# Two-layer modulated transformer encoder with three attention branches and gated feed-forward

A Trainium2 kernel in Tile, and a series of changes to it. Each change is traced through the code, then its result is given.

The kernel turns every weight product except those with `ada_w` into a list of items, each holding up to two 128-row weight blocks loaded by the sync queue and split into a high and a low float32r part for three matmuls per block and token half. A driver loop walks the list, runs token half 0 of an item and, from item 12 on, token half 1 four items later, or sooner where an item in `flush` comes first, and counts these as steps. Functions given to `later` run at a set step, and functions given to `at` run before the steps of a set item; attention, modulation and table building are interleaved this way. Intermediate tiles share a few tags, such as `s4` with twelve slots, `tm` with six and the PSUM tag `tp` with three. Dependencies between engines and the release of slots are derived from the order of tile accesses in the code.

## The inputs

The reference program's inputs, by name, type and shape:

~~~text
x: float32 [1, 256, 1024]
c: float32 [1, 1024]
ada_w: float32 [2, 1024, 6144]
ada_b: float32 [2, 6144]
norm_mix_g: float32 [2, 1024]
norm_ffn_g: float32 [2, 1024]
w_in: float32 [2, 1024, 5024]
na_rpb: float32 [2, 4, 15, 31]
mla_q_norm_g: float32 [2, 256]
mla_kv_norm_g: float32 [2, 128]
mla_w_uq: float32 [2, 256, 384]
mla_w_ukv: float32 [2, 128, 512]
gqa_q_norm_g: float32 [2, 64]
gqa_k_norm_g: float32 [2, 64]
w_br_na: float32 [2, 256, 1024]
w_br_mla: float32 [2, 256, 1024]
w_br_gqa: float32 [2, 512, 1024]
w_out: float32 [2, 1024, 1024]
ffn_w_gate_up: float32 [2, 1024, 5632]
ffn_w_down: float32 [2, 2816, 1024]
final_norm_g: float32 [1024]
~~~

## The kernel

This version passes the check below.

~~~python
from contextlib import ExitStack
import numpy as np
import concourse.bass as bass
import concourse.tile as tile
from concourse import mybir
from concourse._compat import with_exitstack
F32 = mybir.dt.float32
F32R = mybir.dt.float32r
AF = mybir.ActivationFunctionType
ALU = mybir.AluOpType
AX = mybir.AxisListType
P = 128
L = 2
S = 256
D = 1024
NT = S // P
KC = D // P
W = 64
EPS = 1e-6
NEG = -3.0e38
FF = 2816
FFC = FF // P
LAG = 4
DC = 9
DEF = 8
DH = 10
DM = 4
DG = 4
DN = 4
@with_exitstack
def encoder_kernel(ctx: ExitStack, tc: tile.TileContext, x, consts, cols, rows, ada_b, rpb, ada_w, w_in,
                   w_uq, w_ukv, w_na, w_mla, w_gqa, w_out, w_gu, w_dn, fng, out):
    nc = tc.nc
    cpool = ctx.enter_context(tc.tile_pool(name="cpool", bufs=1))
    act = ctx.enter_context(tc.tile_pool(name="act", bufs=2))
    rawp = ctx.enter_context(tc.tile_pool(name="rawp", bufs=5))
    spl = ctx.enter_context(tc.tile_pool(name="spl", bufs=7))
    s4p = ctx.enter_context(tc.tile_pool(name="s4p", bufs=12))
    s2p = ctx.enter_context(tc.tile_pool(name="s2p", bufs=2))
    tmp = ctx.enter_context(tc.tile_pool(name="tmp", bufs=6))
    ppl = ctx.enter_context(tc.tile_pool(name="ppl", bufs=6))
    modp = ctx.enter_context(tc.tile_pool(name="modp", bufs=2))
    smp = ctx.enter_context(tc.tile_pool(name="smp", bufs=4))
    psmm = ctx.enter_context(tc.tile_pool(name="psmm", bufs=4, space=bass.MemoryType.PSUM))
    pstp = ctx.enter_context(tc.tile_pool(name="pstp", bufs=3, space=bass.MemoryType.PSUM))
    pso = ctx.enter_context(tc.tile_pool(name="pso", bufs=1, space=bass.MemoryType.PSUM))
    uid = [0]
    def nm(s):
        uid[0] += 1
        return f"{s}_{uid[0]}"
    def t4(shape, dtype=F32):
        return s4p.tile(shape, dtype, tag="s4", name=nm("s4"))
    def t2(shape, dtype=F32):
        return tmp.tile(shape, dtype, tag="tm", name=nm("tm"))
    def sm(n):
        return smp.tile([P, n], F32, tag=f"sm{n}", name=nm("sm"))
    def tpb():
        return pstp.tile([P, 512], F32, tag="tp", name=nm("tp"))
    x_sb = cpool.tile([P, NT, D], F32, name="x_sb")
    NCOL = cols.shape[1]
    cols_sb = cpool.tile([P, NCOL], F32, name="cols_sb")
    nc.sync.dma_start(cols_sb, cols)
    for t in range(NT):
        nc.sync.dma_start(x_sb[:, t, :], x[t * P:(t + 1) * P, :])
    NCON = consts.shape[1]
    con = cpool.tile([P, NCON], F32, name="con")
    nc.sync.dma_start(con, consts)
    o = 0
    axC = con[:, o:o + 128].rearrange("p (t d) -> p t d", t=NT); o += 128
    axS = con[:, o:o + 128].rearrange("p (t d) -> p t d", t=NT); o += 128
    mlC = con[:, o:o + 64].rearrange("p (t d) -> p t d", t=NT); o += 64
    mlS = con[:, o:o + 64].rearrange("p (t d) -> p t d", t=NT); o += 64
    mask = con[:, o:o + 64]; o += 64
    ident = con[:, o:o + P]; o += P
    ones = cpool.tile([P, 1], F32, name="ones")
    nc.vector.memset(ones, 1.0)
    zero1 = cpool.tile([P, 1], F32, name="zero1")
    nc.vector.memset(zero1, 0.0)
    ones1 = cpool.tile([P, 2], F32R, name="ones1")
    nc.vector.tensor_copy(ones1, ones.to_broadcast([P, 2]))
    onesr = ones1[:, 0:1].to_broadcast([P, P])
    nhalf = cpool.tile([P, 8], F32, name="nhalf")
    nc.vector.memset(nhalf, -0.5)
    sc = cpool.tile([P, KC], F32, name="sc")
    nc.scalar.activation(sc, cols_sb[:, 0:KC], AF.Silu)
    def colp(l, kind, j0, n):
        base = KC + l * 64 + {"b": 0, "gm": 48, "gf": 56}[kind]
        return cols_sb[:, base + j0: base + j0 + n]
    def rstd_of(ms, n):
        r = sm(n)
        nc.gpsimd.tensor_tensor(out=r, in0=ms, in1=nhalf[:, 0:n], op=ALU.pow)
        return r
    mods = {}
    def col_mod(l, m, j0, n, acc):
        if (l, m) not in mods:
            mods[(l, m)] = modp.tile([P, KC], F32, tag=f"c{m}", name=nm("cm"))
        dst = mods[(l, m)][:, j0:j0 + n]
        ps = tpb()
        pv = ps.rearrange("p (j q) -> p j q", j=4)
        for j in range(n):
            nc.tensor.transpose(pv[:, j, :], acc[:, j * P:(j + 1) * P], ident)
        red = sm(4)[:, 0:n]
        nc.vector.tensor_reduce(out=red, in_=pv[:, 0:n, :], op=ALU.add, axis=AX.X)
        bcol = colp(l, "b", m * KC + j0, n)
        if m in (1, 4):
            r2 = sm(4)[:, 0:n]
            nc.vector.tensor_tensor(out=r2, in0=red, in1=bcol, op=ALU.add)
            g = colp(l, "gm" if m == 1 else "gf", j0, n)
            nc.vector.scalar_tensor_tensor(out=dst, in0=r2, scalar=1.0, in1=g, op0=ALU.add, op1=ALU.mult)
        else:
            nc.vector.tensor_tensor(out=dst, in0=red, in1=bcol, op=ALU.add)
    def ada_acc(acc, raw, kc0, nk):
        for j in range(nk):
            kc = kc0 + j
            if kc == 0:
                nc.vector.tensor_scalar_mul(acc, raw[:, j, :], sc[:, 0:1])
            else:
                nc.vector.scalar_tensor_tensor(out=acc, in0=raw[:, j, :], scalar=sc[:, kc:kc + 1], in1=acc,
                                               op0=ALU.mult, op1=ALU.add)
    def ada_units(l, m, hf, row):
        st = {}
        def unit(u):
            def go():
                if u == 0:
                    st["acc"] = modp.tile([P, 512], F32, tag="acc", name=nm("acc"))
                raw = rawp.tile([P, 2, 512], F32, tag="raw", name=nm("raw"))
                c0 = m * D + hf * 512
                nc.sync.dma_start(raw, ada_w[l, u * 256:(u + 1) * 256, c0:c0 + 512].rearrange("(k p) n -> p k n", p=P))
                ada_acc(st["acc"], raw, 2 * u, 2)
                if u == 3:
                    fin()
            return go
        def fin():
            acc = st["acc"]
            if not row:
                later(DG, lambda: col_mod(l, m, hf * 4, 4, acc))
                return
            if hf == 0:
                mods[(l, m)] = modp.tile([P, D], F32, tag="G", name=nm("G"), bufs=1)
            bb = t2([P, 512])
            c0 = m * D + hf * 512
            nc.sync.dma_start(bb, ada_b[l, c0:c0 + 512].partition_broadcast(P))
            ah, al = t2([P, 512], F32R), t2([P, 512], F32R)
            split_to(ah, al, acc)
            def b_():
                ps = tpb()
                nc.tensor.matmul(ps, onesr, ah, start=True, stop=False)
                nc.tensor.matmul(ps, onesr, al, start=False, stop=True)
                nc.vector.tensor_tensor(out=mods[(l, m)][:, hf * 512:(hf + 1) * 512], in0=ps, in1=bb, op=ALU.add)
            later(DG, b_)
        return [unit(u) for u in range(4)]
    def act_tiles():
        return (act.tile([P, KC, S], F32R, tag="hi", name=nm("hi")),
                act.tile([P, KC, S], F32R, tag="lo", name=nm("lo")))
    def split_to(hi_ap, lo_ap, src):
        nc.scalar.copy(hi_ap, src)
        nc.vector.tensor_tensor(out=lo_ap, in0=src, in1=hi_ap.bitcast(F32), op=ALU.subtract)
    def sumsq(t, hf, ss):
        junk = t2([P, 512])
        nc.scalar.activation(junk, x_sb[:, t, hf * 512:(hf + 1) * 512], AF.Square, scale=1.0 / 32.0,
                             accum_out=ss[:, hf:hf + 1])
    def x_rstd(t, ss):
        ms = sm(1)
        nc.gpsimd.tensor_scalar(out=ms, in0=ss[:, 0:1], scalar1=ss[:, 1:2], scalar2=EPS, op0=ALU.add, op1=ALU.add)
        return rstd_of(ms, 1)
    def x_scaled(t, r, hf):
        xs = t2([P, 512])
        nc.vector.tensor_scalar_mul(xs, x_sb[:, t, hf * 512:(hf + 1) * 512], r)
        return xs
    def transposed(xs):
        ps = tpb()
        pv = ps.rearrange("p (j q) -> p j q", j=4)
        for j in range(4):
            nc.tensor.transpose(pv[:, j, :], xs[:, j * P:(j + 1) * P], ident)
        return pv
    def modulate(t, kc0, n, xT, A, B, hT):
        full = t2([P, 512])
        fv = full.rearrange("p (j q) -> p j q", j=4)
        for j in range(n + 1):
            if j < n:
                kc = kc0 + j
                nc.scalar.activation(fv[:, j, :], xT[:, j, :], AF.Identity, scale=A[:, kc:kc + 1], bias=B[:, kc:kc + 1])
            if j >= 1:
                kc = kc0 + j - 1
                split_to(hT[0][:, kc, t * P:(t + 1) * P], hT[1][:, kc, t * P:(t + 1) * P], fv[:, j - 1, :])
    def norm(t, ss, A, B, hT):
        r = x_rstd(t, ss)
        xs = [x_scaled(t, r, hf) for hf in range(2)]
        def b_():
            for hf in range(2):
                modulate(t, hf * 4, 4, transposed(xs[hf]), A, B, hT)
        later(DN, b_)
    items = []
    state = {}
    def add(srcs, nk, n, mm, post=None, pre=()):
        items.append(dict(srcs=srcs, nk=nk, n=n, mm=mm, post=post, pre=list(pre)))
        return items[-1]
    def load_split(it):
        nk, n = it["nk"], it["n"]
        raw = rawp.tile([P, 2, 512], F32, tag="raw", name=nm("raw"))
        c = 0
        for src in it["srcs"]:
            w = src.shape[1]
            nc.sync.dma_start(raw[:, 0:nk, c:c + w], src.rearrange("(k p) n -> p k n", p=P))
            c += w
        hi = spl.tile([P, 2, 512], F32R, tag="whi", name=nm("whi"))
        lo = spl.tile([P, 2, 512], F32R, tag="wlo", name=nm("wlo"))
        split_to(hi[:, 0:nk, 0:n], lo[:, 0:nk, 0:n], raw[:, 0:nk, 0:n])
        it["w"] = (hi, lo)
    def group(units_src, nkc, n, lhs, post, bank=None):
        ps = {}
        nu = (nkc + 1) // 2
        for u in range(nu):
            nk = min(2, nkc - 2 * u)
            def mm(t, it, u=u, nk=nk):
                if u == 0:
                    ps[t] = bank(t) if bank else psmm.tile([P, 512], F32, tag="mm", name=nm("mm"))
                hi, lo = it["w"]
                for n_, (part, w) in enumerate(((0, hi), (0, lo), (1, hi))):
                    for j in range(nk):
                        kc = 2 * u + j
                        nc.tensor.matmul(ps[t][:, 0:n], lhs(t, part, kc), w[:, j, 0:n], start=(kc == 0 and n_ == 0),
                                         stop=(kc == nkc - 1 and n_ == 2))
            pf = None
            if u == nu - 1:
                pf = lambda t: post(t, ps[t])
            add(units_src(u), nk, n, mm, pf)
    def lhs_of(T, off=0):
        return lambda t, part, kc: T[part][:, off + kc, t * P:(t + 1) * P]
    def kslice(w2d, c0, n):
        return lambda u: [w2d[u * 256:(u + 1) * 256, c0:c0 + n]]
    side = {}
    flush = set()
    cur = [0]
    deferred = []
    def later(k, fn):
        deferred.append((cur[0] + k, fn))
    def run_due(now):
        due = [f for d, f in deferred if d <= now]
        deferred[:] = [(d, f) for d, f in deferred if d > now]
        for f in due:
            f()
    def at(i, fn):
        side.setdefault(i, []).append(fn)
    ssn = {}
    def new_ss(key):
        ssn[key] = {t: smp.tile([P, 2], F32, tag="ss", name=nm("ss")) for t in range(NT)}
        return ssn[key]
    def layer(l):
        st = state.setdefault(l, {})
        if "hT" not in st:
            st["hT"] = None
        i0 = len(items)
        def params():
            rw = cpool.tile([P, 384], F32, tag="rw", name=nm("rw"))
            nc.sync.dma_start(rw, rows[l, 0:384].partition_broadcast(P))
            st["rw"] = rw
            gg = t2([P, 128])
            nc.sync.dma_start(gg, rows[l, 384:512].partition_broadcast(P))
            for nme, g0 in (("q", 0), ("k", 64)):
                gC = cpool.tile([P, NT, 64], F32, tag=f"gC{nme}", name=nm("gC"))
                gS = cpool.tile([P, NT, 64], F32, tag=f"gS{nme}", name=nm("gS"))
                g = gg[:, g0:g0 + 64]
                nc.vector.tensor_tensor(out=gC, in0=axC, in1=g.unsqueeze(1).to_broadcast([P, NT, 64]), op=ALU.mult)
                gSv = gS.rearrange("p t (a b i) -> p t a b i", a=2, b=2)
                axv = axS.rearrange("p t (a b i) -> p t a b i", a=2, b=2)
                gv = g.rearrange("p (a b i) -> p a b i", a=2, b=2)
                for t in range(NT):
                    for b in range(2):
                        nc.vector.tensor_tensor(out=gSv[:, t, :, b, :], in0=axv[:, t, :, b, :], in1=gv[:, :, 1 - b, :],
                                                op=ALU.mult)
                st["gC" + nme], st["gS" + nme] = gC, gS
            st["kpe"] = cpool.tile([P, NT, 32], F32, tag="kpe", name=nm("kpe"))
            st["rq"] = cpool.tile([P, NT, 8], F32, tag="rq", name=nm("rq"))
        def na_bias():
            st["bias"] = []
            st["hk"] = []
            for t in range(NT):
                hk = t4([P, 16, W])
                for r in range(2):
                    base = rpb[l, 2 * t + r]
                    src = bass.AP(tensor=base.tensor, offset=base.offset, ap=[[1, W], [127, 16], [1, W]])
                    nc.sync.dma_start(hk[r * W:(r + 1) * W], src)
                st["hk"].append(hk)
        def na_mask():
            for t in range(NT):
                hk, b = st["hk"][t], t4([P, 16, W])
                rev = bass.AP(tensor=hk.tensor, offset=hk.offset + W - 1, ap=[list(hk.ap[0]), [W, 16], [-1, W]])
                for h in range(4):
                    nc.vector.tensor_tensor(out=b[:, 4 * h:4 * h + 4, :], in0=rev[:, 4 * h:4 * h + 4, :],
                                            in1=mask.unsqueeze(1).to_broadcast([P, 4, W]), op=ALU.add)
                st["bias"].append(b)
        def lazy(key, shape):
            if key not in st:
                st[key] = t4(shape)
            return st[key]
        win = w_in[l]
        def post_g1(t, ps):
            c = t2([P, 416])
            nc.scalar.copy(c, ps[:, 0:416])
            junk = t2([P, 512])
            s = sm(2)
            nc.scalar.activation(junk[:, 0:256], c[:, 0:256], AF.Square, scale=1.0 / 16.0, accum_out=s[:, 0:1])
            nc.scalar.activation(junk[:, 256:384], c[:, 256:384], AF.Square, scale=float(128.0 ** -0.5),
                                 accum_out=s[:, 1:2])
            ms = sm(2)
            rw = st["rw"]
            cn = t2([P, 384])
            with tc.high_priority():
                nc.vector.tensor_scalar_add(ms, s, EPS)
                r = rstd_of(ms, 2)
                nc.vector.scalar_tensor_tensor(out=cn[:, 0:256], in0=c[:, 0:256], scalar=r[:, 0:1], in1=rw[:, 0:256],
                                               op0=ALU.mult, op1=ALU.mult)
                nc.vector.scalar_tensor_tensor(out=cn[:, 256:384], in0=c[:, 256:384], scalar=r[:, 1:2],
                                               in1=rw[:, 256:384], op0=ALU.mult, op1=ALU.mult)
            def b_():
                tpt = tpb()
                tv = tpt.rearrange("p (j q) -> p j q", j=4)
                for j in range(3):
                    nc.tensor.transpose(tv[:, j, :], cn[:, j * P:(j + 1) * P], ident)
                cT = t4([P, 2, 3, P], F32R)
                st.setdefault("cT", {})[t] = cT
                with tc.high_priority():
                    split_to(cT[:, 0], cT[:, 1], tv[:, 0:3, :])
                kr = c[:, 384:416]
                kpe = st["kpe"][:, t, :]
                ab = t2([P, 2, 32])
                a, b = ab[:, 0], ab[:, 1]
                nc.vector.tensor_tensor(out=a, in0=kr, in1=mlC[:, t, :], op=ALU.mult)
                for h in range(2):
                    nc.vector.tensor_tensor(out=b[:, h * 16:(h + 1) * 16], in0=kr[:, (1 - h) * 16:(2 - h) * 16],
                                            in1=mlS[:, t, h * 16:(h + 1) * 16], op=ALU.mult)
                nc.vector.tensor_tensor(out=kpe, in0=a, in1=b, op=ALU.add)
            later(DC, b_)
        def post_ga(t, ps):
            q = t2([P, 512])
            nc.scalar.copy(q, ps)
            def b_():
                tpt = tpb()
                tv = tpt.rearrange("p (j q) -> p j q", j=4)
                for j in range(4):
                    nc.tensor.transpose(tv[:, j, :], q[:, j * P:(j + 1) * P], ident)
                nc.scalar.copy(lazy("qkT", [P, 4, S])[:, :, t * P:(t + 1) * P], tv)
            later(DEF, b_)
        def rope64(dst, tmpv, xin, C, Sg, H):
            xv = xin.rearrange("p (h d) -> p h d", h=H)
            nc.vector.tensor_tensor(out=dst.rearrange("p (h d) -> p h d", h=H), in0=xv,
                                    in1=C.unsqueeze(1).to_broadcast([P, H, 64]), op=ALU.mult)
            x5 = xin.rearrange("p (h a b i) -> p h a b i", h=H, a=2, b=2)
            t5 = tmpv.rearrange("p (h a b i) -> p h a b i", h=H, a=2, b=2)
            s4 = Sg.rearrange("p (a b i) -> p a b i", a=2, b=2)
            for b in range(2):
                nc.vector.tensor_tensor(out=t5[:, :, :, b, :], in0=x5[:, :, :, 1 - b, :],
                                        in1=s4[:, :, b, :].unsqueeze(1).to_broadcast([P, H, 2, 16]), op=ALU.mult)
            nc.vector.tensor_tensor(out=dst, in0=dst, in1=tmpv, op=ALU.add)
        def post_gc(t, ps):
            g = lazy("gcv", [P, NT, 512])[:, t, :]
            nc.scalar.copy(g, ps)
            k = g[:, 256:384]
            junk = t2([P, 512])
            nc.scalar.activation(junk[:, 0:128], k, AF.Square, scale=0.125)
            ssk = sm(2)
            nc.vector.tensor_reduce(out=ssk, in_=junk[:, 0:128].rearrange("p (h d) -> p h d", h=2), op=ALU.add, axis=AX.X)
            ms = sm(2)
            nc.vector.tensor_scalar_add(ms, ssk, EPS)
            r = rstd_of(ms, 2)
            rt = t2([P, 512])
            rope64(rt[:, 0:128], rt[:, 128:256], k, st["gCk"][:, t, :], st["gSk"][:, t, :], 2)
            kd = rt[:, 256:512].rearrange("p (h u d) -> p h u d", h=2, u=2)
            for u in range(2):
                nc.vector.tensor_tensor(out=kd[:, :, u, :], in0=rt[:, 0:128].rearrange("p (h d) -> p h d", h=2),
                                        in1=r.unsqueeze(2).to_broadcast([P, 2, 64]), op=ALU.mult)
            def b_():
                tpt = tpb()
                tv = tpt.rearrange("p (j q) -> p j q", j=4)
                for j in range(2):
                    nc.tensor.transpose(tv[:, j, :], rt[:, 256 + j * P:256 + (j + 1) * P], ident)
                if t == 0:
                    st["kcT"] = s2p.tile([P, 2, S], F32, tag="s2", name=nm("kcT"))
                nc.scalar.copy(st["kcT"][:, :, t * P:(t + 1) * P], tv[:, 0:2, :])
            later(DEF, b_)
        def post_gd(t, ps):
            q = t2([P, 512])
            nc.scalar.copy(q, ps)
            a = t2([P, 512])
            nc.scalar.activation(a, q, AF.Square, scale=0.125)
            ssq = sm(8)
            nc.vector.tensor_reduce(out=ssq, in_=a.rearrange("p (h d) -> p h d", h=8), op=ALU.add, axis=AX.X)
            ms = sm(8)
            nc.vector.tensor_scalar_add(ms, ssq, EPS)
            r = rstd_of(ms, 8)
            nc.gpsimd.tensor_scalar_mul(st["rq"][:, t, :], r, 0.125)
            rt = t2([P, 512])
            rope64(rt, a, q, st["gCq"][:, t, :], st["gSq"][:, t, :], 8)
            def b_():
                tpt = tpb()
                tv = tpt.rearrange("p (j q) -> p j q", j=4)
                for j in range(4):
                    nc.tensor.transpose(tv[:, j, :], rt[:, j * P:(j + 1) * P], ident)
                nc.scalar.copy(lazy("qcT", [P, 4, S])[:, :, t * P:(t + 1) * P], tv)
            later(3 if l == 0 else DEF, b_)
        def heads_T(src, dst, t):
            tpt = tpb()
            tv = tpt.rearrange("p (j q) -> p j q", j=4)
            for h in range(4):
                nc.tensor.transpose(tv[0:96, h, :], src[:, h * 96:(h + 1) * 96], ident)
            nc.scalar.copy(dst[0:96, :, t * P:(t + 1) * P], tv[0:96, :, :])
        def post_uq(t, ps):
            q = t2([P, 384])
            nc.scalar.copy(q, ps[:, 0:384])
            qv = q.rearrange("p (h d) -> p h d", h=4)
            pe = qv[:, :, 64:96]
            a = t2([P, 2, 4, 32])
            nc.vector.tensor_tensor(out=a[:, 0], in0=pe, in1=mlC[:, t, :].unsqueeze(1).to_broadcast([P, 4, 32]),
                                    op=ALU.mult)
            for b in range(2):
                nc.vector.tensor_tensor(out=a[:, 1, :, b * 16:(b + 1) * 16], in0=pe[:, :, (1 - b) * 16:(2 - b) * 16],
                                        in1=mlS[:, t, b * 16:(b + 1) * 16].unsqueeze(1).to_broadcast([P, 4, 16]),
                                        op=ALU.mult)
            nc.vector.tensor_tensor(out=pe, in0=a[:, 0], in1=a[:, 1], op=ALU.add)
            later(DEF, lambda: heads_T(q, lazy("qmT", [P, 4, S]), t))
        def post_ukv(t, ps):
            pv = ps.rearrange("p (h u d) -> p h u d", h=4, u=2)
            if t == 0:
                st["vb"] = s2p.tile([P, NT, 256], F32, tag="s2", name=nm("vb"))
            k = t2([P, 384])
            kv = k.rearrange("p (h d) -> p h d", h=4)
            nc.scalar.copy(st["vb"][:, t, :].rearrange("p (h d) -> p h d", h=4), pv[:, :, 1, :])
            nc.scalar.copy(kv[:, :, 0:64], pv[:, :, 0, :])
            nc.vector.tensor_copy(kv[:, :, 64:96], st["kpe"][:, t, :].unsqueeze(1).to_broadcast([P, 4, 32]))
            later(DEF, lambda: heads_T(k, lazy("kmT", [P, 4, S]), t))
        hlhs = lambda t, part, kc: st["hT"][part][:, kc, t * P:(t + 1) * P]
        clhs = lambda off: (lambda t, part, kc: st["cT"][t][:, part, off + kc, :])
        group(kslice(win, 768, 416), 8, 416, hlhs, post_g1)
        group(kslice(win, 0, 512), 8, 512, hlhs, post_ga)
        group(lambda u: [win[u * 256:(u + 1) * 256, 512:768], win[u * 256:(u + 1) * 256, 1696:1952]], 8, 512, hlhs,
              post_gc, bank=(lambda t: tpb() if t else pso.tile([P, 512], F32, tag="o", name=nm("o"))) if l == 0 else None)
        if l == 0:
            g = [items[i0 + 4 * j:i0 + 4 * j + 4] for j in range(3)]
            items[i0:i0 + 12] = [v for abc in zip(*g) for v in abc]
            group(kslice(win, 1184, 512), 8, 512, hlhs, post_gd)
        group(lambda u: [w_uq[l]], 2, 384, clhs(0), post_uq)
        group(lambda u: [w_ukv[l]], 1, 512, clhs(2), post_ukv)
        if l > 0:
            group(kslice(win, 1184, 512), 8, 512, hlhs, post_gd)
        iG = len(items)
        st["gate"] = {}
        def post_gate(gi):
            def f(t, ps):
                if t == 0:
                    st["gate"][gi] = t4([P, NT, 512])
                nc.scalar.activation(st["gate"][gi][:, t, :], ps, AF.Tanh, scale=0.5)
            return f
        for gi in range(6):
            group(kslice(win, 1952 + gi * 512, 512), 8, 512, hlhs, post_gate(gi))
        iB = len(items)
        def scores(branch, hs):
            ops = []
            for h in hs:
                if branch == "mla":
                    q = lambda t, h=h: st["qmT"][0:96, h, t * P:(t + 1) * P]
                    k = st["kmT"][0:96, h, :]
                else:
                    rows_ = slice((h % 2) * 64, (h % 2) * 64 + 64)
                    src, k = ("qkT", st["qkT"][rows_, 2 + h // 2, :]) if branch == "na" else \
                        ("qcT", st["kcT"][rows_, h // 4, :])
                    q = lambda t, h=h, rows_=rows_, src=src: st[src][rows_, h // 2, t * P:(t + 1) * P]
                ops.append((q, k, tpb().rearrange("p (t k) -> p t k", t=NT)))
            for t in range(NT):
                for q, k, sv in ops:
                    nc.tensor.matmul(sv[:, t, :], q(t), k, start=True, stop=True)
            return [sv for _, _, sv in ops]
        def softmax(branch, h, sv):
            pt = ppl.tile([P, NT, S], F32, tag="pp", name=nm("P"))
            src = sv
            if branch == "na":
                for t in range(NT):
                    nc.vector.scalar_tensor_tensor(
                        out=pt[:, t, :], in0=sv[:, t, :], scalar=0.125,
                        in1=st["bias"][t].rearrange("p (h r) c -> p h (r c)", h=4)[:, h, :],
                        op0=ALU.mult, op1=ALU.add)
                src = pt
            mx = sm(2)
            nc.vector.tensor_reduce(out=mx, in_=src, op=ALU.max, axis=AX.X, negate=True)
            scale = [1.0, 1.0]
            nb = mx
            if branch == "mla":
                scale = [float(96.0 ** -0.5)] * 2
                nb = sm(2)
                nc.vector.tensor_scalar_mul(nb, mx, scale[0])
            elif branch == "gqa":
                scale = [st["rq"][:, t, h:h + 1] for t in range(NT)]
                nb = sm(2)
                nc.vector.tensor_tensor(out=nb, in0=mx, in1=st["rq"][:, :, h], op=ALU.mult)
            rs = sm(2)
            for t in range(NT):
                nc.scalar.activation(pt[:, t, :], src[:, t, :], AF.Exp, bias=nb[:, t:t + 1], scale=scale[t],
                                     accum_out=rs[:, t:t + 1])
            rc = sm(2)
            nc.vector.reciprocal(rc, rs)
            for t in range(NT):
                nc.scalar.activation(pt[:, t, :], pt[:, t, :], AF.Copy, scale=rc[:, t:t + 1])
            return pt
        def attn_pair(branch, h0):
            pts, ptTs = [], [None, None]
            def s1():
                svs = scores(branch, (h0, h0 + 1))
                for i in range(2):
                    pts.append(softmax(branch, h0 + i, svs[i]))
            def s2(i):
                tv = tpb().rearrange("p (k q) -> p k q", k=NT)
                for k in range(NT):
                    for t in range(NT):
                        nc.tensor.transpose(tv[:, k, t * P:(t + 1) * P], pts[i][:, t, k * P:(k + 1) * P], ident)
                ptTs[i] = ppl.tile([P, NT, S], F32, tag="pp", name=nm("PT"))
                if i == 0:
                    nc.vector.tensor_copy(ptTs[i], tv)
                else:
                    nc.scalar.copy(ptTs[i], tv)
            def s3():
                j = (h0 % 4) // 2
                if j == 0:
                    st["o"] = pso.tile([P, 2, S], F32, tag="o", name=nm("o"))
                ov = st["o"]
                for k in range(NT):
                    for i in range(2):
                        h = h0 + i
                        if branch == "na":
                            v = st["gcv"][:, k, h * 64:(h + 1) * 64]
                        elif branch == "mla":
                            v = st["vb"][:, k, h * 64:(h + 1) * 64]
                        else:
                            v = st["gcv"][:, k, 384 + (h // 4) * 64:384 + (h // 4 + 1) * 64]
                        nc.tensor.matmul(ov[i * 64:(i + 1) * 64, j, :], v, ptTs[i][:, k, :], start=(k == 0),
                                         stop=(k == NT - 1))
                if j == 1:
                    if st.get("oT") is None:
                        st["oT"] = act_tiles()
                    c0 = {"na": 0, "mla": 2, "gqa": 4 + 2 * (h0 // 4)}[branch]
                    split_to(st["oT"][0][:, c0:c0 + 2, :], st["oT"][1][:, c0:c0 + 2, :], ov)
            return [s1, s3, lambda: s2(0), lambda: s2(1)]
        pairs = []
        for br in ("na", "gqa", "mla") if l == 0 else ("na", "mla", "gqa"):
            pairs += [attn_pair(br, h) for h in range(0, 8 if br == "gqa" else 4, 2)]
        s = iG
        span = (iB - 2) - s
        seq = []
        for p, tasks in enumerate(pairs):
            seq += [(4 * (p + d) + o, f) for (d, o), f in zip(((0, 0), (2, 1), (1, 2), (1, 3)), tasks)]
        nseq = max(k for k, _ in seq) + 1
        for k, f in sorted(seq, key=lambda v: v[0]):
            at(s + (k * span) // nseq, f)
        flush.add(i0)
        at(i0 + (7 if l == 0 else 0), params)
        at(i0 + (12 if l == 0 else 8), na_bias)
        at(i0 + (17 if l == 0 else 8), na_mask)
        st["m"] = {}
        def post_br(bi, cg):
            def f(t, ps):
                g = st["gate"][bi * 2 + cg][:, t, :]
                if bi == 0:
                    m = t2([P, 512])
                    st["m"][t] = m
                    nc.vector.scalar_tensor_tensor(out=m, in0=g, scalar=1.0, in1=ps, op0=ALU.add, op1=ALU.mult)
                    return
                m = st["m"][t]
                y = t2([P, 512])
                nc.vector.scalar_tensor_tensor(out=y, in0=g, scalar=1.0, in1=ps, op0=ALU.add, op1=ALU.mult)
                nc.vector.tensor_tensor(out=m, in0=m, in1=y, op=ALU.add)
                if bi == 2:
                    if st.get("mT") is None:
                        st["mT"] = act_tiles()
                    def b_():
                        tpt = tpb()
                        tv = tpt.rearrange("p (j q) -> p j q", j=4)
                        for j in range(4):
                            nc.tensor.transpose(tv[:, j, :], m[:, j * P:(j + 1) * P], ident)
                        hi = st["mT"][0][:, cg * 4:cg * 4 + 4, t * P:(t + 1) * P]
                        lo = st["mT"][1][:, cg * 4:cg * 4 + 4, t * P:(t + 1) * P]
                        nc.scalar.mul(hi, tv, 0.5)
                        nc.vector.scalar_tensor_tensor(out=lo, in0=tv, scalar=0.5, in1=hi.bitcast(F32), op0=ALU.mult,
                                                       op1=ALU.subtract)
                    later(DM, b_)
            return f
        olhs = lambda off: (lambda t, part, kc: st["oT"][part][:, off + kc, t * P:(t + 1) * P])
        for cg in range(2):
            for bi, (wt, nk, off) in enumerate(((w_na[l], 2, 0), (w_mla[l], 2, 2), (w_gqa[l], 4, 4))):
                group(kslice(wt, cg * 512, 512), nk, 512, olhs(off), post_br(bi, cg))
        iO = len(items)
        flush.add(iO)
        def post_res(key, m, after, half=None):
            def f_(cg):
                def f(t, ps):
                    G = mods[(l, m)][:, cg * 512:(cg + 1) * 512]
                    xa = x_sb[:, t, cg * 512:(cg + 1) * 512]
                    y = t2([P, 512])
                    nc.vector.tensor_tensor(out=y, in0=ps, in1=G, op=ALU.mult)
                    nc.vector.tensor_tensor(out=xa, in0=xa, in1=y, op=ALU.add)
                    if key not in ssn:
                        new_ss(key)
                    sumsq(t, cg, ssn[key][t])
                    if cg == 1:
                        after(t)
                    elif half:
                        half(t)
                return f
            return f_
        def after_mix(t):
            if t == 0:
                st["h2T"] = act_tiles()
            norm(t, ssn[(l, "f")][t], mods[(l, 4)], mods[(l, 3)], st["h2T"])
        mlhs = lambda t, part, kc: st["mT"][part][:, kc, t * P:(t + 1) * P]
        pr = post_res((l, "f"), 2, after_mix)
        for cg in range(2):
            group(kslice(w_out[l], cg * 512, 512), 8, 512, mlhs, pr(cg))
        iF = len(items)
        flush.add(iF)
        st["hid"] = {}
        st["sg"] = {}
        flhs = lambda t, part, kc: st["h2T"][part][:, kc, t * P:(t + 1) * P]
        def hid_out(gi, n, t, sgv, up):
            hd = t2([P, 512])
            nc.vector.tensor_tensor(out=hd[:, 0:n], in0=sgv, in1=up, op=ALU.mult)
            nj = n // P
            def b_():
                tpt = tpb()
                tv = tpt.rearrange("p (j q) -> p j q", j=4)
                for j in range(nj):
                    nc.tensor.transpose(tv[:, j, :], hd[:, j * P:(j + 1) * P], ident)
                ht = t4([P, 2, 4, P], F32R)
                st["hid"][(gi, t)] = ht
                split_to(ht[:, 0, 0:nj], ht[:, 1, 0:nj], tv[:, 0:nj])
            later(DH, b_)
        def post_gt(gi):
            def f(t, ps):
                sg = t2([P, 512])
                nc.scalar.activation(sg, ps, AF.Silu)
                st["sg"][(gi, t)] = sg
            return f
        def post_up(gi):
            return lambda t, ps: hid_out(gi, 512, t, st["sg"][(gi, t)], ps)
        def post_last(t, ps):
            sg = t2([P, 512])
            nc.scalar.activation(sg[:, 0:256], ps[:, 0:256], AF.Silu)
            hid_out(5, 256, t, sg[:, 0:256], ps[:, 256:512])
        wg = w_gu[l]
        for gi in range(5):
            group(kslice(wg, gi * 512, 512), 8, 512, flhs, post_gt(gi))
            group(kslice(wg, FF + gi * 512, 512), 8, 512, flhs, post_up(gi))
        group(lambda u: [wg[u * 256:(u + 1) * 256, 2560:2816], wg[u * 256:(u + 1) * 256, FF + 2560:FF + 2816]], 8, 512,
              flhs, post_last)
        iD = len(items)
        def after_ffn(t):
            if l + 1 < L:
                s_ = state.setdefault(l + 1, {"hT": None})
                if t == 0:
                    s_["hT"] = act_tiles()
                norm(t, ssn[(l, "n")][t], mods[(l + 1, 1)], mods[(l + 1, 0)], s_["hT"])
            else:
                r = x_rstd(t, ssn[(l, "n")][t])
                for hf in range(2):
                    y = t2([P, 512])
                    if hf == 0:
                        nc.scalar.activation(y, state["xg"][t], AF.Copy, scale=r)
                    else:
                        nc.vector.scalar_tensor_tensor(out=y, in0=x_sb[:, t, 512:1024], scalar=r,
                                                       in1=state["fng"][:, 512:1024], op0=ALU.mult, op1=ALU.mult)
                    nc.sync.dma_start(out[t * P:(t + 1) * P, hf * 512:(hf + 1) * 512], y)
        def half_ffn(t):
            if l + 1 == L:
                xg = ppl.tile([P, 512], F32, tag="pp", name=nm("xg"))
                nc.vector.tensor_tensor(out=xg, in0=x_sb[:, t, 0:512], in1=state["fng"][:, 0:512], op=ALU.mult)
                state.setdefault("xg", {})[t] = xg
        dlhs = lambda t, part, kc: st["hid"][(kc // 4, t)][:, part, kc % 4, :]
        pr2 = post_res((l, "n"), 5, after_ffn, half_ffn)
        for cg in range(2):
            group(kslice(w_dn[l], cg * 512, 512), FFC, 512, dlhs, pr2(cg))
        iE = len(items)
        def spread(units, a, b):
            n = len(units)
            for i, f in enumerate(units):
                at(a + (i * (b - a)) // n, f)
        spread([f for m, row in ((2, True), (4, False), (3, False)) for hf in range(2) for f in ada_units(l, m, hf, row)],
               i0 + 24, iB + 4)
        un = [f for hf in range(2) for f in ada_units(l, 5, hf, True)]
        if l + 1 < L:
            un += [f for m in (1, 0) for hf in range(2) for f in ada_units(l + 1, m, hf, False)]
        else:
            def load_fng():
                f = t4([P, D])
                nc.sync.dma_start(f, fng.partition_broadcast(P))
                state["fng"] = f
            at(iF + 30, load_fng)
        spread(un, iF + 10, iD)
    state[0] = {"hT": None}
    ss0 = new_ss((0, "m"))
    for l in range(L):
        layer(l)
    xT0 = {}
    warm_w = ppl.tile([P, 512], F32R, tag="pp", name="warm_w")
    nc.vector.tensor_copy(warm_w, zero1.to_broadcast([P, 512]))
    warm_ps = pso.tile([P, 512], F32, tag="o", name="warm_ps")
    def warm(n):
        for _ in range(n):
            nc.tensor.matmul(warm_ps, warm_w[:, 0:P], warm_w, start=True, stop=True)
    def last_pe():
        return next(i for i in reversed(nc.cur_bb.bb.instructions) if i.engine == mybir.EngineType.PE)
    def first_x():
        xT = act.tile([P, KC, S], F32, tag="lo", name=nm("xT"))
        for hf in range(2):
            xT0[hf] = xT[:, hf * 4:hf * 4 + 4, :]
        for t in range(NT):
            for hf in range(2):
                sumsq(t, hf, ss0[t])
            r = x_rstd(t, ss0[t])
            for hf in range(2):
                nc.scalar.copy(xT0[hf][:, :, t * P:(t + 1) * P], transposed(x_scaled(t, r, hf)))
        state[0]["hT"] = act_tiles()
        mods[(0, 1)] = modp.tile([P, KC], F32, tag="c1", name=nm("cm"))
        mods[(0, 0)] = modp.tile([P, KC], F32, tag="c0", name=nm("cm"))
    def first_loads(q):
        raws = []
        for v in range(4):
            raw = t4([P, 2, 2, 256])
            for mi, m in enumerate((1, 0)):
                c0 = m * D + q * 256
                nc.sync.dma_start(raw[:, :, mi, :], ada_w[0, v * 256:(v + 1) * 256, c0:c0 + 256].rearrange(
                    "(k p) n -> p k n", p=P))
            raws.append(raw.rearrange("p k m n -> p k (m n)"))
        return raws
    scz = ppl.tile([P, KC, 32], F32, tag="pp", name="scz")
    nc.vector.memset(scz, 0.0)
    nc.vector.tensor_copy(scz[:, :, 0], sc)
    def first_sums(q, raws):
        ps = tpb()
        for kc in range(KC):
            j = kc % 4
            nc.tensor.matmul(ps[32 * j:32 * j + 32, :], scz[:, kc, :], raws[kc // 2][:, kc % 2, :], start=(kc < 4),
                             stop=(kc >= 4), tile_position=(0, 32 * j))
        four = t2([P, 512])
        nc.scalar.copy(four, ps)
        return four
    def first_mod(q, four):
        pv = tpb().rearrange("p (j q) -> p j q", j=4)
        for j in range(4):
            nc.tensor.transpose(pv[:, j, :], four[:, j * P:(j + 1) * P], ident)
        red = sm(4)
        nc.vector.tensor_reduce(out=red, in_=pv.rearrange("p j (r z) -> p j r z", z=32)[:, :, :, 0], op=ALU.add, axis=AX.X)
        with tc.high_priority():
            first_apply(q, red)
    def first_apply(q, red):
        k0 = 2 * q
        A, B, hT = mods[(0, 1)], mods[(0, 0)], state[0]["hT"]
        r2 = sm(2)
        nc.vector.tensor_tensor(out=r2, in0=red[:, 0:2], in1=colp(0, "b", KC + k0, 2), op=ALU.add)
        nc.vector.scalar_tensor_tensor(out=A[:, k0:k0 + 2], in0=r2, scalar=1.0, in1=colp(0, "gm", k0, 2), op0=ALU.add,
                                       op1=ALU.mult)
        nc.vector.tensor_tensor(out=B[:, k0:k0 + 2], in0=red[:, 2:4], in1=colp(0, "b", k0, 2), op=ALU.add)
        full = t2([P, 2, S])
        for j in range(2):
            kc = k0 + j
            xv = xT0[q // 2][:, kc % 4, :]
            nc.scalar.activation(hT[0][:, kc, :], xv, AF.Identity, scale=A[:, kc:kc + 1], bias=B[:, kc:kc + 1])
            nc.vector.tensor_scalar(out=full[:, j, :], in0=xv, scalar1=A[:, kc:kc + 1], scalar2=B[:, kc:kc + 1],
                                    op0=ALU.mult, op1=ALU.add)
        for j in range(2):
            kc = k0 + j
            nc.vector.tensor_tensor(out=hT[1][:, kc, :], in0=full[:, j, :], in1=hT[0][:, kc, :].bitcast(F32),
                                    op=ALU.subtract)
    def run_mm(t, i):
        it = items[i]
        it["mm"](t, it)
        if it["post"]:
            it["post"](t)
    def step(t, i):
        run_due(cur[0])
        run_mm(t, i)
        cur[0] += 1
    pend = []
    for i, it in enumerate(items):
        if i in flush:
            while pend:
                step(1, pend.pop(0))
        if i == 0:
            raws = first_loads(0)
            with tc.manual_schedule(engines={mybir.EngineType.PE}):
                warm(16)
                first_x()
                four = first_sums(0, raws)
                warm(1)
                first_mod(0, four)
                warm(1)
        for f in side.get(i, ()):
            f()
        load_split(it)
        if i < 12:
            q1 = i // 3 + 1
            if i % 3 == 1 and q1 < 4:
                raws = first_loads(q1)
            with tc.issue_after(last_pe()), tc.manual_schedule(engines={mybir.EngineType.PE}):
                if i % 3 == 1 and q1 < 4:
                    four = first_sums(q1, raws)
                if i % 3 == 2 and q1 < 4:
                    first_mod(q1, four)
                step(0, i)
                step(1, i)
            continue
        if len(pend) >= LAG:
            step(1, pend.pop(0))
        step(0, i)
        pend.append(i)
    while pend:
        step(1, pend.pop(0))
    run_due(10 ** 9)
def _tables():
    f = np.float32
    t = np.arange(S)
    pos_t, pos_r, pos_c = t.astype(f), (t // W).astype(f), (t % W).astype(f)
    def cs(pos):
        half = 16
        inv = f(1.0) / (f(10000.0) ** (np.arange(half, dtype=f) / f(half)))
        ang = (pos[:, None] * inv[None, :]).astype(f)
        c, s = np.cos(ang).astype(f), np.sin(ang).astype(f)
        return np.concatenate([c, c], 1), np.concatenate([-s, s], 1)
    rC, rS = cs(pos_r)
    cC, cS = cs(pos_c)
    mC, mS = cs(pos_t)
    axC, axS = np.concatenate([rC, cC], 1), np.concatenate([rS, cS], 1)
    def tok(a):
        return a.reshape(NT, P, -1).transpose(1, 0, 2).reshape(P, -1)
    q = np.arange(P) % W
    ws = np.clip(q - 8, 0, W - 16)
    kc = np.arange(W)
    valid = (kc[None, :] >= ws[:, None]) & (kc[None, :] < ws[:, None] + 16)
    mask = np.where(valid, 0.0, NEG).astype(f)
    return np.ascontiguousarray(np.concatenate([tok(axC), tok(axS), tok(mC), tok(mS), mask, np.eye(P, dtype=f)], 1),
                                dtype=f)
def _layout(inputs):
    a = {k: np.ascontiguousarray(v) for k, v in inputs.items()}
    def col(v):
        return v.reshape(-1, P).T
    cols = np.concatenate([col(a["c"].reshape(D))] + [
        np.concatenate([col(a["ada_b"][l]), col(a["norm_mix_g"][l]), col(a["norm_ffn_g"][l])], 1) for l in range(L)], 1)
    rows = np.concatenate([a["mla_q_norm_g"], a["mla_kv_norm_g"], a["gqa_q_norm_g"], a["gqa_k_norm_g"]], 1)
    rp = np.zeros((L, 4, 15, 127), np.float32)
    rp[..., 48:79] = a["na_rpb"]
    rp = rp[..., ::-1]
    rp = np.stack([rp[:, :, 7 - r:11 - r] for r in range(4)], 1).reshape(L, 4, 16, 127)
    return [
        ("x", a["x"].reshape(S, D)), ("consts", _tables()), ("cols", cols), ("rows", rows), ("ada_b", a["ada_b"]),
        ("rpb", rp), ("ada_w", a["ada_w"]), ("w_in", a["w_in"]), ("w_uq", a["mla_w_uq"]), ("w_ukv", a["mla_w_ukv"]),
        ("w_na", a["w_br_na"]), ("w_mla", a["w_br_mla"]), ("w_gqa", a["w_br_gqa"]), ("w_out", a["w_out"]),
        ("w_gu", a["ffn_w_gate_up"]), ("w_dn", a["ffn_w_down"]), ("fng", a["final_norm_g"]),
    ]
def kernel(**inputs):
    import concourse.bacc as _bacc
    from concourse.bass_utils import run_bass_kernel_spmd as _run
    nc = _bacc.Bacc("TRN2", target_bir_lowering=False, num_devices=1)
    arrays, args = {}, []
    for name, arr in _layout(inputs):
        arr = np.ascontiguousarray(arr)
        arrays[f"in_{name}_dram"] = arr
        args.append(nc.dram_tensor(f"in_{name}_dram", arr.shape, mybir.dt.from_np(arr.dtype), kind="ExternalInput").ap())
    args.append(nc.dram_tensor("out_0_dram", (S, D), F32, kind="ExternalOutput").ap())
    with tile.TileContext(nc) as tc:
        encoder_kernel(tc, *args)
    r = _run(nc, [arrays], core_ids=[0])
    return r.results[0]["out_0_dram"].reshape(1, S, D)
~~~

## The check

Each version is built for the chip and then run in the instruction-level simulator with its race detector on. The run must end, and the outputs must be finite and agree with the reference within bounds. A version can fail by a data race (a PSUM bank conflict among them), a semaphore race, a deadlock, NaN or inf, wrong values, a read of memory that it has not written, or a refusal by the build. The simulator fills memory that was never written with NaN and refuses most reads of bytes that still belong to an earlier tile. Tile gives a tile its slot at its first write; tiles of one tag take their slots in the order in which the code first writes them, while other ready work may be reordered; a deadlock over slots is found when the kernel is built.

## Change 1, to the kernel above

~~~diff
--- before.py
+++ after.py
@@ -74,8 +74,6 @@
     ident = con[:, o:o + P]; o += P
     ones = cpool.tile([P, 1], F32, name="ones")
     nc.vector.memset(ones, 1.0)
-    zero1 = cpool.tile([P, 1], F32, name="zero1")
-    nc.vector.memset(zero1, 0.0)
     ones1 = cpool.tile([P, 2], F32R, name="ones1")
     nc.vector.tensor_copy(ones1, ones.to_broadcast([P, 2]))
     onesr = ones1[:, 0:1].to_broadcast([P, P])
@@ -216,11 +214,12 @@
                 if u == 0:
                     ps[t] = bank(t) if bank else psmm.tile([P, 512], F32, tag="mm", name=nm("mm"))
                 hi, lo = it["w"]
-                for n_, (part, w) in enumerate(((0, hi), (0, lo), (1, hi))):
-                    for j in range(nk):
-                        kc = 2 * u + j
-                        nc.tensor.matmul(ps[t][:, 0:n], lhs(t, part, kc), w[:, j, 0:n], start=(kc == 0 and n_ == 0),
-                                         stop=(kc == nkc - 1 and n_ == 2))
+                for j in range(nk):
+                    kc = 2 * u + j
+                    first, last = kc == 0, kc == nkc - 1
+                    nc.tensor.matmul(ps[t][:, 0:n], lhs(t, 0, kc), hi[:, j, 0:n], start=first, stop=False)
+                    nc.tensor.matmul(ps[t][:, 0:n], lhs(t, 0, kc), lo[:, j, 0:n], start=False, stop=False)
+                    nc.tensor.matmul(ps[t][:, 0:n], lhs(t, 1, kc), hi[:, j, 0:n], start=False, stop=last)
             pf = None
             if u == nu - 1:
                 pf = lambda t: post(t, ps[t])
@@ -274,17 +273,13 @@
             st["rq"] = cpool.tile([P, NT, 8], F32, tag="rq", name=nm("rq"))
         def na_bias():
             st["bias"] = []
-            st["hk"] = []
             for t in range(NT):
                 hk = t4([P, 16, W])
                 for r in range(2):
                     base = rpb[l, 2 * t + r]
                     src = bass.AP(tensor=base.tensor, offset=base.offset, ap=[[1, W], [127, 16], [1, W]])
                     nc.sync.dma_start(hk[r * W:(r + 1) * W], src)
-                st["hk"].append(hk)
-        def na_mask():
-            for t in range(NT):
-                hk, b = st["hk"][t], t4([P, 16, W])
+                b = t4([P, 16, W])
                 rev = bass.AP(tensor=hk.tensor, offset=hk.offset + W - 1, ap=[list(hk.ap[0]), [W, 16], [-1, W]])
                 for h in range(4):
                     nc.vector.tensor_tensor(out=b[:, 4 * h:4 * h + 4, :], in0=rev[:, 4 * h:4 * h + 4, :],
@@ -304,15 +299,14 @@
             nc.scalar.activation(junk[:, 256:384], c[:, 256:384], AF.Square, scale=float(128.0 ** -0.5),
                                  accum_out=s[:, 1:2])
             ms = sm(2)
+            nc.vector.tensor_scalar_add(ms, s, EPS)
+            r = rstd_of(ms, 2)
             rw = st["rw"]
             cn = t2([P, 384])
-            with tc.high_priority():
-                nc.vector.tensor_scalar_add(ms, s, EPS)
-                r = rstd_of(ms, 2)
-                nc.vector.scalar_tensor_tensor(out=cn[:, 0:256], in0=c[:, 0:256], scalar=r[:, 0:1], in1=rw[:, 0:256],
-                                               op0=ALU.mult, op1=ALU.mult)
-                nc.vector.scalar_tensor_tensor(out=cn[:, 256:384], in0=c[:, 256:384], scalar=r[:, 1:2],
-                                               in1=rw[:, 256:384], op0=ALU.mult, op1=ALU.mult)
+            nc.vector.scalar_tensor_tensor(out=cn[:, 0:256], in0=c[:, 0:256], scalar=r[:, 0:1], in1=rw[:, 0:256],
+                                           op0=ALU.mult, op1=ALU.mult)
+            nc.vector.scalar_tensor_tensor(out=cn[:, 256:384], in0=c[:, 256:384], scalar=r[:, 1:2], in1=rw[:, 256:384],
+                                           op0=ALU.mult, op1=ALU.mult)
             def b_():
                 tpt = tpb()
                 tv = tpt.rearrange("p (j q) -> p j q", j=4)
@@ -320,8 +314,7 @@
                     nc.tensor.transpose(tv[:, j, :], cn[:, j * P:(j + 1) * P], ident)
                 cT = t4([P, 2, 3, P], F32R)
                 st.setdefault("cT", {})[t] = cT
-                with tc.high_priority():
-                    split_to(cT[:, 0], cT[:, 1], tv[:, 0:3, :])
+                split_to(cT[:, 0], cT[:, 1], tv[:, 0:3, :])
                 kr = c[:, 384:416]
                 kpe = st["kpe"][:, t, :]
                 ab = t2([P, 2, 32])
@@ -553,7 +546,6 @@
         flush.add(i0)
         at(i0 + (7 if l == 0 else 0), params)
         at(i0 + (12 if l == 0 else 8), na_bias)
-        at(i0 + (17 if l == 0 else 8), na_mask)
         st["m"] = {}
         def post_br(bi, cg):
             def f(t, ps):
@@ -697,14 +689,6 @@
     for l in range(L):
         layer(l)
     xT0 = {}
-    warm_w = ppl.tile([P, 512], F32R, tag="pp", name="warm_w")
-    nc.vector.tensor_copy(warm_w, zero1.to_broadcast([P, 512]))
-    warm_ps = pso.tile([P, 512], F32, tag="o", name="warm_ps")
-    def warm(n):
-        for _ in range(n):
-            nc.tensor.matmul(warm_ps, warm_w[:, 0:P], warm_w, start=True, stop=True)
-    def last_pe():
-        return next(i for i in reversed(nc.cur_bb.bb.instructions) if i.engine == mybir.EngineType.PE)
     def first_x():
         xT = act.tile([P, KC, S], F32, tag="lo", name=nm("xT"))
         for hf in range(2):
@@ -741,14 +725,9 @@
         nc.scalar.copy(four, ps)
         return four
     def first_mod(q, four):
-        pv = tpb().rearrange("p (j q) -> p j q", j=4)
+        red = tpb()
         for j in range(4):
-            nc.tensor.transpose(pv[:, j, :], four[:, j * P:(j + 1) * P], ident)
-        red = sm(4)
-        nc.vector.tensor_reduce(out=red, in_=pv.rearrange("p j (r z) -> p j r z", z=32)[:, :, :, 0], op=ALU.add, axis=AX.X)
-        with tc.high_priority():
-            first_apply(q, red)
-    def first_apply(q, red):
+            nc.tensor.matmul(red[:, j:j + 1], four[:, j * P:(j + 1) * P], ones, start=True, stop=True)
         k0 = 2 * q
         A, B, hT = mods[(0, 1)], mods[(0, 0)], state[0]["hT"]
         r2 = sm(2)
@@ -783,13 +762,8 @@
                 step(1, pend.pop(0))
         if i == 0:
             raws = first_loads(0)
-            with tc.manual_schedule(engines={mybir.EngineType.PE}):
-                warm(16)
-                first_x()
-                four = first_sums(0, raws)
-                warm(1)
-                first_mod(0, four)
-                warm(1)
+            first_x()
+            first_mod(0, first_sums(0, raws))
         for f in side.get(i, ()):
             f()
         load_split(it)
@@ -797,7 +771,7 @@
             q1 = i // 3 + 1
             if i % 3 == 1 and q1 < 4:
                 raws = first_loads(q1)
-            with tc.issue_after(last_pe()), tc.manual_schedule(engines={mybir.EngineType.PE}):
+            with tc.manual_schedule(engines={mybir.EngineType.PE}):
                 if i % 3 == 1 and q1 < 4:
                     four = first_sums(q1, raws)
                 if i % 3 == 2 and q1 < 4:
~~~

The change removes the warm-up matmuls and priority hints, reorders the split matmuls by `kc`, folds `na_mask` into `na_bias`, and sums `four` by matmuls against `ones`. Two things are to be checked: whether the four one-column matmuls into `red` give the sums that the transposes and reduction gave, and whether the `s4` slots can serve `hk` and `b` in their new first-write order.

`first_sums` writes all 128 rows of its bank, and `scz` holds `sc` in column 0 and zeros in the other 31. In `four` only rows 0, 32, 64 and 96 are non-zero, so contracting 128 rows against `ones` adds just the four rows that the reduction picked with `[:, :, :, 0]`. Each of the four matmuls has `start=True` and is complete alone. The Trainium skill's page on PSUM says that this flag clears written-bits over the bank and leaves data, so columns 0 to 3 all survive. `group` keeps its three products per `kc`, with one start and one stop.

At item 12 of layer 0 the sixteen `first_loads` tiles have all their readers earlier in the code, and only `gcv` is live. `hk`, `b`, `hk`, `b` raise the count to at most five of twelve slots. In layer 1 twelve `hid` tiles come before them, and `flush.add(i0)` puts every matmul that reads those ahead of `na_bias`. No slot that `hk` or `b` takes waits for later code.

Verdict: it passes the check.

Result: the version passed the check.

## Change 2, on top of change 1

~~~diff
--- before.py
+++ after.py
@@ -558,7 +558,7 @@
                 m = st["m"][t]
                 y = t2([P, 512])
                 nc.vector.scalar_tensor_tensor(out=y, in0=g, scalar=1.0, in1=ps, op0=ALU.add, op1=ALU.mult)
-                nc.vector.tensor_tensor(out=m, in0=m, in1=y, op=ALU.add)
+                nc.gpsimd.tensor_tensor(out=m, in0=m, in1=y, op=ALU.add)
                 if bi == 2:
                     if st.get("mT") is None:
                         st["mT"] = act_tiles()
@@ -661,7 +661,7 @@
         def half_ffn(t):
             if l + 1 == L:
                 xg = ppl.tile([P, 512], F32, tag="pp", name=nm("xg"))
-                nc.vector.tensor_tensor(out=xg, in0=x_sb[:, t, 0:512], in1=state["fng"][:, 0:512], op=ALU.mult)
+                nc.gpsimd.tensor_tensor(out=xg, in0=x_sb[:, t, 0:512], in1=state["fng"][:, 0:512], op=ALU.mult)
                 state.setdefault("xg", {})[t] = xg
         dlhs = lambda t, part, kc: st["hid"][(kc // 4, t)][:, part, kc % 4, :]
         pr2 = post_res((l, "n"), 5, after_ffn, half_ffn)
~~~

The change moves the running add into `m` in `post_br` and the product that fills `xg` in `half_ffn` from the Vector engine to GpSimd. Two things are to be checked: whether every operand of the two moved instructions lies in SBUF, and whether `m`, `y` and `xg` are ordered against their producers and readers on other engines, with their slots held until GpSimd finishes.

In `post_br` both `m` and `y` come from `t2`, in SBUF. The instruction that reads `ps` is the `scalar_tensor_tensor` above the add, and it stays on the Vector engine. In `half_ffn`, `xg` lies in `ppl`, `x_sb` in `cpool` and `state["fng"]` in `s4p`. GpSimd meets no PSUM operand, which the Trainium skill's page on PSUM forbids it.

`m` is written by the Vector engine at `bi` 0, updated by GpSimd at `bi` 1 and 2, and read by the transposes that `later(DM, b_)` queues after the second add. These are tracked accesses, so semaphores follow that order, and a slot is released after its last accessor. In code order three `m` tiles are live at most, and each `y` dies with its add: four of six `tm` slots.

`xg` reads columns 0 to 511 of `x_sb` after the `cg` 0 add, and afterwards only columns 512 to 1023 are written. ScalarE reads it in `after_ffn`, and two `xg` tiles fit six `pp` slots.

Verdict: it passes the check.

Result: the version passed the check.

## Change 3, on top of change 1

~~~diff
--- before.py
+++ after.py
@@ -266,7 +266,7 @@
                 gv = g.rearrange("p (a b i) -> p a b i", a=2, b=2)
                 for t in range(NT):
                     for b in range(2):
-                        nc.vector.tensor_tensor(out=gSv[:, t, :, b, :], in0=axv[:, t, :, b, :], in1=gv[:, :, 1 - b, :],
+                        nc.gpsimd.tensor_tensor(out=gSv[:, t, :, b, :], in0=axv[:, t, :, b, :], in1=gv[:, :, 1 - b, :],
                                                 op=ALU.mult)
                 st["gC" + nme], st["gS" + nme] = gC, gS
             st["kpe"] = cpool.tile([P, NT, 32], F32, tag="kpe", name=nm("kpe"))
@@ -282,7 +282,7 @@
                 b = t4([P, 16, W])
                 rev = bass.AP(tensor=hk.tensor, offset=hk.offset + W - 1, ap=[list(hk.ap[0]), [W, 16], [-1, W]])
                 for h in range(4):
-                    nc.vector.tensor_tensor(out=b[:, 4 * h:4 * h + 4, :], in0=rev[:, 4 * h:4 * h + 4, :],
+                    nc.gpsimd.tensor_tensor(out=b[:, 4 * h:4 * h + 4, :], in0=rev[:, 4 * h:4 * h + 4, :],
                                             in1=mask.unsqueeze(1).to_broadcast([P, 4, W]), op=ALU.add)
                 st["bias"].append(b)
         def lazy(key, shape):
~~~

The change moves the `gS` table products in `params` and the mask additions in `na_bias` from the Vector engine to GpSimd. Two things are to be checked: whether GpSimd's reads through the hand-built reversed pattern `rev` are ordered after the loads of `hk` and before its slot's release, and whether each `gS` write is ordered against `rope64`'s reads in both layers.

`rev` starts at element 63, steps `W` over 16 rows and -1 over 64 elements, so it covers elements 0 to 1023 of each partition's row and nothing outside it; dim 0 is `hk.ap[0]`. It is built on `hk.tensor`, which two loads of 64 partitions fill. The four GpSimd additions are therefore recorded as readers of both loads, and the release of `hk` depends on all four. The first-write order stays `hk`, `b`, `hk`, `b`, and the Vector engine reads `b` in `softmax` from item 18 on, behind GpSimd's writes.

For each of `gSq` and `gSk` the loops over `t` and `b` make four writes of 32 elements, filling 2 × 64. `params` runs at item 7 in layer 0 and at `i0` in layer 1, and the first `rope64` read comes from `post_gc` at `i0 + 11` in both. Each tag has one `cpool` slot, so layer 1's first write waits for layer 0's last `rope64` reads, which stand earlier in the code and need nothing from layer 1. All operands lie in SBUF.

Verdict: it passes the check.

Result: the version passed the check.

## Change 4, on top of change 1

~~~diff
--- before.py
+++ after.py
@@ -319,11 +319,11 @@
                 kpe = st["kpe"][:, t, :]
                 ab = t2([P, 2, 32])
                 a, b = ab[:, 0], ab[:, 1]
-                nc.vector.tensor_tensor(out=a, in0=kr, in1=mlC[:, t, :], op=ALU.mult)
+                nc.gpsimd.tensor_tensor(out=a, in0=kr, in1=mlC[:, t, :], op=ALU.mult)
                 for h in range(2):
-                    nc.vector.tensor_tensor(out=b[:, h * 16:(h + 1) * 16], in0=kr[:, (1 - h) * 16:(2 - h) * 16],
+                    nc.gpsimd.tensor_tensor(out=b[:, h * 16:(h + 1) * 16], in0=kr[:, (1 - h) * 16:(2 - h) * 16],
                                             in1=mlS[:, t, h * 16:(h + 1) * 16], op=ALU.mult)
-                nc.vector.tensor_tensor(out=kpe, in0=a, in1=b, op=ALU.add)
+                nc.gpsimd.tensor_tensor(out=kpe, in0=a, in1=b, op=ALU.add)
             later(DC, b_)
         def post_ga(t, ps):
             q = t2([P, 512])
@@ -391,7 +391,7 @@
                 for j in range(4):
                     nc.tensor.transpose(tv[:, j, :], rt[:, j * P:(j + 1) * P], ident)
                 nc.scalar.copy(lazy("qcT", [P, 4, S])[:, :, t * P:(t + 1) * P], tv)
-            later(3 if l == 0 else DEF, b_)
+            later(DEF, b_)
         def heads_T(src, dst, t):
             tpt = tpb()
             tv = tpt.rearrange("p (j q) -> p j q", j=4)
~~~

The change moves the `kpe` rotation in `post_g1` to GpSimd and defers the `qcT` transposes of `post_gd` by `DEF` steps in both layers. Two things are to be checked: whether `kpe` is complete before `post_ukv` copies it, and whether both token halves of layer 0's `qcT` are written, in program order, before the first gqa `scores` reads them.

`post_g1` registers `b_` at steps 18 and 19, so with `DC = 9` `kpe` is written at steps 27 and 28. `post_ukv` copies it at steps 31 and 38. Counted from layer 1's start, the writes fall at steps 12 and 19 and the copies at 23 and 30. All operands are in SBUF, and the dependency carries each write to its copy.

The four items of `post_gd`'s group in layer 0 are 12 to 15. Item 15 runs half 0 at step 27, and `LAG` brings half 1 at step 34, so with `DEF = 8` the `qcT` copies fall due at steps 35 and 42. The first gqa pair is `p` = 2 and `k` = 8; with `span` 22 and `nseq` 38 it lands at item 18 + 176 // 38 = 22. Item 21 ends with step 39, and item 22 runs its side tasks before step 40.

There `scores` reads columns 128 to 255 of `qcT` for `t` = 1, while only half 0's copy has been written. The twelve `s4` slots have already carried sixteen `first_loads` tiles, so that half can still hold an earlier tile's bytes; step 42 writes it too late.

Verdict: it reads memory that it has not written, or goes out of bounds.

Result: the version read memory that it had not written, or went out of bounds.

~~~text
RuntimeError: Attempt to read data for sbuf tensor s4_207_925 (id: 188) accessed memory that's potentially conflicting with
  - s4_89_465 (line 52, id: 86)
~~~
